# A change to a kernel

A Trainium2 kernel in raw Bass. Each change is traced through the code before it is run; then its result is given, and at the end why.

## The inputs

From the reference program:

~~~python
D_MODEL = 1024
BATCH = 1
SEQ = 1024
DEPTH = 2
DEC_BATCH = 8
DEC_SEQ = 4
PAST_LEN = 2048
PAGE_SIZE = 128
N_A = DEPTH // 2
N_B = DEPTH - N_A
POOL_WINDOWS = (2, 4, 8, 16)
N_POOL_GROUPS = len(POOL_WINDOWS)
W_A = 2 * D_MODEL
GW = W_A // N_POOL_GROUPS
POOL_BUF = max(POOL_WINDOWS) - 1
HEAD_DIM = 64
N_HEADS = D_MODEL // HEAD_DIM
W_B = N_HEADS * HEAD_DIM
Q_BLOCK = 128
EPS = 1e-6
NEG = -1e30
F_BIAS_CENTER = 3.0
kernel_name = 'yoco_pool_forgetting_attention_step'
_drawn_inputs = setup_inputs
def setup_inputs(seed: int = 0) -> dict:
    key = jax.random.key(seed)
    ks = jax.random.split(key, 24)
    f32 = jnp.float32
    n_pages = PAST_LEN // PAGE_SIZE
    n_used = DEC_BATCH * n_pages
    n_phys = n_used + n_used // 4
    nrm = lambda k, s, sc: jax.random.normal(k, s, f32) * sc
    page_table = jax.random.permutation(ks[0], n_phys)[:n_used].reshape(DEC_BATCH, n_pages).astype(jnp.int32)
    kv_w = jnp.concatenate([
        nrm(ks[1], (D_MODEL, 2 * W_B), D_MODEL ** -0.5),
        nrm(ks[2], (D_MODEL, N_HEADS), 0.1 * D_MODEL ** -0.5)], axis=1)
    return {
        'x_prompt': nrm(ks[3], (BATCH, SEQ, D_MODEL), 1.0),
        'x_sample': nrm(ks[4], (DEC_BATCH, DEC_SEQ, D_MODEL), 1.0),
        'state_pool': nrm(ks[5], (N_A, DEC_BATCH, POOL_BUF, W_A), 1.0),
        'cache_k': nrm(ks[6], (n_phys, PAGE_SIZE, N_HEADS, HEAD_DIM), 1.0),
        'cache_v': nrm(ks[7], (n_phys, PAGE_SIZE, N_HEADS, HEAD_DIM), 1.0),
        'cache_logf': jax.nn.log_sigmoid(F_BIAS_CENTER + nrm(ks[8], (n_phys, PAGE_SIZE, N_HEADS), 0.5)),
        'page_table': page_table,
        'c_prompt': nrm(ks[9], (BATCH, D_MODEL), 1.0),
        'c_sample': nrm(ks[10], (DEC_BATCH, D_MODEL), 1.0),
        'ada_w': nrm(ks[11], (DEPTH, D_MODEL, 3 * D_MODEL), 0.5 * D_MODEL ** -0.5),
        'ada_b': nrm(ks[12], (DEPTH, 3 * D_MODEL), 0.02),
        'pre_g': 1.0 + nrm(ks[13], (DEPTH, D_MODEL), 0.05),
        'post_g': 1.0 + nrm(ks[14], (DEPTH, D_MODEL), 0.05),
        'a_in_w': nrm(ks[15], (N_A, D_MODEL, 2 * W_A), D_MODEL ** -0.5),
        'a_grp_w': nrm(ks[16], (N_A, N_POOL_GROUPS, GW, GW), GW ** -0.5),
        'a_scale': 1.0 + nrm(ks[17], (N_A, W_A), 0.1),
        'a_out_w': nrm(ks[18], (N_A, W_A, D_MODEL), W_A ** -0.5),
        'kv_g': 1.0 + nrm(ks[19], (D_MODEL,), 0.05),
        'kv_w': kv_w,
        'f_b': F_BIAS_CENTER + nrm(ks[20], (N_HEADS,), 0.5),
        'b_in_w': nrm(ks[21], (N_B, D_MODEL, 2 * W_B), D_MODEL ** -0.5),
        'b_out_w': nrm(ks[22], (N_B, W_B, D_MODEL), W_B ** -0.5),
    }
def setup_inputs(seed=0):
    import zlib
    import numpy as np
    out = dict(_drawn_inputs(seed))
    spreads = {}
    factors = {'cache_logf': 3.233, 'post_g': 2.787}
    for name, (base, spread) in spreads.items():
        noise = np.random.default_rng([zlib.crc32(name.encode()), seed]).standard_normal(out[name].shape)
        drawn = base * np.exp(spread * noise) if base else spread * noise
        out[name] = __import__('jax').numpy.asarray(drawn.astype(out[name].dtype))
    for name, factor in factors.items():
        out[name] = (out[name] * factor).astype(out[name].dtype)
    return out
~~~

## The kernel

This version passes the check below. Parts that the changes do not touch are left out, as marked.

~~~python
from contextlib import ExitStack
import concourse.bass as bass
from concourse import mybir
ALU = mybir.AluOpType
ACT = mybir.ActivationFunctionType
AX_X = mybir.AxisListType.X
F32 = mybir.dt.float32
F32R = mybir.dt.float32r
I32 = mybir.dt.int32
P = 128
D = 1024
KD = D // P
SEQ = 1024
QB = SEQ // P
NB = 8
NT = 4
NS = NB * NT
T = SEQ + NS
TT = QB + 1
NCH = 3
CH = T // NCH
W_A = 2 * D
KA = W_A // P
WINDOWS = (2, 4, 8, 16)
NG = len(WINDOWS)
GT = KA // NG
HIST = max(WINDOWS) - 1
SEG = HIST + NT
UW = HIST + SEQ + NB * SEG
NCOND = 1 + NB
NH = 16
HD = 64
NP = NH // 2
# ... lines 34 to 37 left out
EPS = 1e-6
NEG = -1e30
BANK = 512
RAW = 2
SPL = 2
# ... lines 43 to 48 stand in the diff
def stream_weights(sp, w, jobs):
    for j, src in enumerate(jobs):
        stream_weight(sp, w, j, src)
def stream_weight(sp, w, j, src):
    if j >= RAW:
        sp.wait_ge(w["split"], j - RAW + 1)
    sp.dma_start(w["raw"][:, j % RAW, 0:src.shape[1], 0:src.shape[2]], src).then_inc(
        w["landed"][j % RAW], 16)
def split_first_high(act, w, src):
    kt = src.shape[1]
    act.wait_ge(w["landed"][0], 16)
    act.copy(w["hi"][:, 0, 0:kt, :], w["raw"][:, 0, 0:kt, :]).then_inc(w["hi_ready"], 1)
def split_first_low(dve, w, src):
    kt = src.shape[1]
    dve.wait_ge(w["hi_ready"], 1)
    dve.tensor_tensor(w["lo"][:, 0, 0:kt, :], w["raw"][:, 0, 0:kt, :], w["hi"][:, 0, 0:kt, :].bitcast(F32),
                      ALU.subtract).then_inc(w["split"], 1)
def split_weights(pool, w, jobs):
    pool.wait_ge(w["split"], 1)
    for j, src in enumerate(jobs):
        if j == 0:
            continue
        kt = src.shape[1]
        raw, hi, lo = (w[n][:, j % r, 0:kt, :] for n, r in (("raw", RAW), ("hi", SPL), ("lo", SPL)))
        pool.wait_ge(w["landed"][j % RAW], 16 * (j // RAW + 1))
        if j >= SPL:
            pool.wait_ge(w["used"], j - SPL + 1)
# ... lines 76 to 81 stand in the diff
    for k in range(kt):
        if moving_ready is not None:
            pe.wait_ge(moving_ready, k0 + k + 1)
        for s, (wt, act) in enumerate(((hi, act_hi), (hi, act_lo), (lo, act_hi))):
# ... lines 86 to 93 left out
def build(nc, x_prompt, x_sample, state_pool, cache_k, cache_v, cache_logf, page_table, c_prompt,
# ... lines 95 to 99 left out
    base = (nc.sbuf_base + 31) // 32 * 32
    top = nc.sbuf_usable_end // 32 * 32
    size = {F32: 4, F32R: 4, I32: 4}
    class Arena:
        def __init__(self, at):
            self.at = at
        def take(self, name, shape, dt=F32):
            n = size[dt]
            for d in shape[1:]:
                n *= d
            t = nc.alloc_sbuf_tensor_at(name, shape, dt, offset=self.at)
            self.at = (self.at + n + 31) // 32 * 32
            assert self.at <= top, (name, self.at - top)
            return t
    stage_sems = []
    def sem(name):
        stage_sems.append(nc.alloc_semaphore(name))
        return stage_sems[-1]
# ... lines 118 to 121 left out
    def end_stage():
        nc.clear_and_free_semaphores(list(stage_sems))
        stage_sems.clear()
        nc.all_engine_barrier()
    def scratch(name, shape):
        return nc.dram_tensor(name, shape, F32, kind="Internal").ap()
    gate_d = scratch("gate_d", (2, NCOND, D))
# ... lines 129 to 136 left out
    x_p = x_prompt.rearrange("a (t p) d -> p (a t) d", p=P)
    x_s = x_sample.rearrange("b t d -> (b t) d")
# ... lines 139 to 146 left out
    def w_tiles(mat, k0, kt, n0, n):
        return mat[k0 * P:(k0 + kt) * P, n0:n0 + n].rearrange("(k p) n -> p k n", p=P)
    keep = Arena(base)
    ident = keep.take("ident", [P, P])
    modA = keep.take("modA", [P, 2, KD, NCOND])
    modB = keep.take("modB", [P, 2, KD, NCOND])
    kvg = keep.take("kvg", [P, KD])
    asc = keep.take("asc", [P, KA])
# ... lines 155 to 158 left out
    act_at = keep.at
    actH = keep.take("actH", [P, KA, T], F32R)
    actL_at = keep.at
    actL = keep.take("actL", [P, KA, T], F32R)
    free = keep.at
# ... lines 164 to 167 left out
    ps = ctx.enter_context(nc.psum_tensor("ps", [P, 8, BANK], F32))
    acc = [ps[:, 0:3, :], ps[:, 3:6, :]]
# ... lines 170 to 174 left out
            "landed": [sem(f"w_landed_{tag}{i}") for i in range(RAW)],
            "hi_ready": sem(f"w_hi_ready_{tag}"),
            "split": sem(f"w_split_{tag}"),
            "used": sem(f"w_used_{tag}"),
        }
    def chainer(name):
        s, n = sem(name), [0]
        def link(eng, ins):
            n[0] += 1
            ins.then_inc(s, 1)
            eng.wait_ge(s, n[0])
        return link
# ... lines 187 to 196 stand in the diff
            self.full = sem(f"full_{tag}")
            self.rounds = [(g, k) for g in range(QB // 4) for k in range(KD)]
        def parts(self, lo, hi):
            nt = len(self.targets)
            for n in range(lo, hi):
# ... lines 202 to 204 left out
        def pe(self, pe, x_tok, x_ready, x_count, lo=0, hi=None):
            nt, hi = len(self.targets), len(self.rounds) if hi is None else hi
            for n in range(lo, hi):
                g, k = self.rounds[n]
                pe.wait_ge(x_ready, x_count(4 * g + 3))
# ... lines 210 to 216 stand in the diff
            if hi < n:
                return
# ... lines 219 to 225 stand in the diff
            for m, k0, A, B, g, k, n in self.parts(0, len(self.rounds)):
                act.wait_ge(self.full, m + 1)
                act.copy(actH[:, k0 + k, g * BANK:(g + 1) * BANK], self.tmp[:, m % self.TMP, :]).then_inc(self.high, 1)
        def low_part(self, eng, m, k0, g, k):
            cols = slice(g * BANK, (g + 1) * BANK)
            eng.wait_ge(self.high, m + 1)
            eng.tensor_tensor(actL[:, k0 + k, cols], self.tmp[:, m % self.TMP, :],
                              actH[:, k0 + k, cols].bitcast(F32), ALU.subtract).then_inc(self.low[m % 2], 1)
        def pool(self, pool, lo=0, hi=None):
            for m, k0, A, B, g, k, n in self.parts(lo, len(self.rounds) if hi is None else hi):
                if m % 2:
                    self.low_part(pool, m, k0, g, k)
        def dve(self, dve, link, lo=0, hi=None):
            tmp, hi = self.tmp, len(self.rounds) if hi is None else hi
# ... lines 240 to 246 stand in the diff
                    ins = dve.tensor_scalar(t, src, A[:, k, 0:1], B[:, k, 0:1], ALU.mult, ALU.add)
                else:
                    ins = dve.tensor_scalar(t, src, A[:, k:k + 1], None, ALU.mult)
                ins.then_inc(self.full, 1)
# ... lines 251 to 255 left out
            self.low_part(dve, m - 2, *every[m - 2])
            dve.wait_ge(self.low[0], m // 2)
# ... lines 258 to 264 stand in the diff
                v = t.rearrange("p (k b t) -> p k b t", k=KD, b=NB)
                s4 = src.rearrange("p (k b t) -> p k b t", k=KD, b=NB)
                for k in range(KD):
                    if B is not None:
                        bc = A[:, k, 1:NCOND].unsqueeze(2).broadcast_to([P, NB, NT])
                        ins = dve.tensor_tensor(v[:, k], s4[:, k], bc, ALU.mult)
                    else:
                        ins = dve.tensor_scalar(v[:, k], s4[:, k], A[:, k:k + 1], None, ALU.mult)
                link(dve, ins)
                if B is not None:
                    for k in range(KD):
                        bc = B[:, k, 1:NCOND].unsqueeze(2).broadcast_to([P, NB, NT])
                        ins = dve.tensor_tensor(v[:, k], v[:, k], bc, ALU.add)
# ... lines 278 to 449 stand in the diff
            c0 = gr * GT * P
            for i in range(GT):
                jobs.append(w_tiles(a_in_w[0], 0, KD, c0 + i * P, P))
                kinds.append(("u", gr, i))
            for i0 in range(0, GT, 2):
                for i in (i0, i0 + 1):
                    jobs.append(w_tiles(a_in_w[0], 0, KD, W_A + c0 + i * P, P))
                    kinds.append(("z", gr, i))
# ... lines 458 to 517 stand in the diff
                    if j >= 2:
                        act.wait_ge(s_pout[j % 2], 32 * (j // 2))
                    act.copy(po_p[:, j % 2], ps[0:HIST, 7, 0:P]).then_inc(s_pkfree, 1)
                    act.copy(po_s[:, j % 2], ps[0:NB * HIST, 7, P:2 * P]).then_inc(s_pkfree, 1)
                    act.wait_ge(s_pkfree, 2 * (j + 1))
                    c = slice(j * P, (j + 1) * P)
                    act.dma_start(pool_prompt[0, 0, :, c], po_p[:, j % 2]).then_inc(s_pout[j % 2], 16)
                    act.dma_start(pool_sample[0].rearrange("b r c -> (b r) c")[:, c],
                                  po_s[:, j % 2]).then_inc(s_pout[j % 2], 16)
# ... lines 527 to 529 left out
                for n, (kind, gr, i) in enumerate(kinds):
                    j = gr * GT + i
                    A = acc[n % 2]
# ... lines 533 to 536 left out
                    if kind == "u":
# ... lines 538 to 547 left out
                        act.copy(actH[:, PH + i, :], pooled[:, :]).then_inc(s_ph, 1)
                        late_u.append(j)
                    else:
                        if j >= 2:
                            act.wait_ge(s_g, j - 1)
                        act.activation(as_thirds(sz[:, j % 2]), thirds(A), ACT.Silu).then_inc(s_sz, 1)
                    while late_u and (late_u[0] < j or kind != "u"):
# ... lines 555 to 568 stand in the diff
                    j = gr * GT + i
# ... lines 570 to 578 stand in the diff
                        while step < size_w:
                            lo = 2 * step - 1
                            link(dve, dve.tensor_tensor(win[:, at, lo:UW], src[:, lo:UW], src[:, lo - step:UW - step], ALU.add))
                            src, ws, at, step = win[:, at], W_s[at], 1 - at, 2 * step
# ... lines 583 to 601 left out
                        dve.tensor_tensor(actL[:, PH + i, :], pooled[:, :], actH[:, PH + i, :].bitcast(F32),
                                          ALU.subtract).then_inc(s_pl, 1)
                    elif kind == "m":
                        dve.wait_ge(w["used"], n + 1)
                        dve.wait_ge(s_sz, j + 1)
                        if j >= 2:
                            dve.wait_ge(s_gout[j % 2], 16 * (j // 2))
# ... lines 609 to 614 stand in the diff
            self.turned = sem(f"rows_turned_{tag}")
            self.read = sem(f"rows_read_{tag}")
        def pe(self, pe, m, src):
            for q, tiles in enumerate(self.PARTS):
                c = 3 * m + q
                bank = 6 + c % 2
                if c >= 2:
                    pe.wait_ge(self.read, c - 1)
                for i in tiles:
                    r = rows_of(i)
                    mm = pe.transpose(ps[0:r, bank, (i % 4) * P:(i % 4 + 1) * P],
                                      src[:, i * P:i * P + r], ident[:, :])
                mm.then_inc(self.turned, 1)
        def dve(self, dve, m, dst):
            for q, tiles in enumerate(self.PARTS):
                bank = 6 + (3 * m + q) % 2
                dve.wait_ge(self.turned, 3 * m + q + 1)
                r = rows_of(tiles[0])
                dve.tensor_copy(dst[0:r, tiles[0]:tiles[-1] + 1, :],
                                ps[0:r, bank, 0:len(tiles) * P].rearrange("p (i n) -> p i n", n=P)).then_inc(self.read, 1)
# ... lines 635 to 651 left out
        def bank(self, g, k):
            return 2 * ((3 * g + 2) % 4) + k % 2
        def pe(self, pe, g, k, x_tok, x_ready):
            nt, q = len(self.targets), g * KD + k
            pe.wait_ge(x_ready, 3 * (g + 1))
            if k >= 2:
                pe.wait_ge(self.full, nt * (q - 1))
            tiles = [t for t in TOKEN_GROUPS[g] if t < QB]
            for i in range(len(tiles)):
                mm = pe.transpose(ps[:, self.bank(g, k), i * P:(i + 1) * P], x_tok[:, i, k * P:(k + 1) * P], ident[:, :])
            mm.then_inc(self.turned, 1)
# ... lines 663 to 669 left out
        def act(self, act, g):
            n = self.cols(g).stop - self.cols(g).start
            for m, slot, A, B, k in self.parts(g):
                act.wait_ge(self.full, m + 1)
                act.copy(actH[:, slot, self.cols(g)], self.tmp[:, m % 4, 0:n]).then_inc(self.high, 1)
# ... lines 675 to 679 left out
        def pool(self, pool, g):
            for m, slot, A, B, k in self.parts(g):
                if self.lower[m][0] == 1:
                    self.low_part(pool, g, m, slot)
# ... lines 684 to 738 left out
        junk = Arena(postg_at).take(f"junk_{tag}", [P, D])
        tmp = a.take(f"tmp_{tag}", [P, 4, 3 * P])
        ss = a.take(f"ss_{tag}", [P, 2, TT])
        rstd = a.take(f"rstd_{tag}", [P, 2, TT])
        jobs = [mat[k * P:(k + 1) * P, :].rearrange("p (a n) -> p a n", a=KD) for g in TOKEN_GROUPS for k in range(nk)]
        s_in = [sem(f"s_in_{tag}{i}") for i in range(4)]
        s_high, s_low = sem(f"s_high_{tag}"), sem(f"s_low_{tag}")
        s_g, s_gs, s_G, s_init = (sem(f"{n}_{tag}") for n in ("s_gin", "s_gsin", "s_G", "s_init"))
        s_x = [sem(f"s_x{i}_{tag}") for i in range(3)]
        s_y, s_ya, s_yd = (sem(f"{n}_{tag}") for n in ("s_y", "s_ya", "s_yd"))
        s_ss, s_ss2, s_var, s_std = (sem(f"{n}_{tag}") for n in ("s_ss", "s_ss2", "s_var", "s_std"))
        s_scaled, s_new, s_xn, s_out = sem(f"s_scaled_{tag}"), sem(f"s_new_{tag}"), sem(f"s_xn_{tag}"), s_xout[layer]
        link = chainer(f"dve_chain_{tag}")
        normed = GroupTranspose(tag, targets, tmp) if targets else None
        each = 2 if targets else 1
# ... lines 754 to 779 left out
            def _(pool):
                split_weights(pool, w, jobs)
                if normed:
                    normed.pool(pool, len(TOKEN_GROUPS) - 1)
# ... lines 784 to 918 left out
        kinds = [("k", p) for p in range(NP)] + [(x, p) for x in "vqz" for p in range(NP)]
# ... lines 920 to 922 left out
        jobs = [w_tiles(col[x][0], 0, KD, col[x][1] + p * P, NH if x == "f" else P) for x, p in kinds]
        tiles = [x for x in kinds if x[0] != "f"]
# ... lines 925 to 933 left out
        link, alink = chainer("dve_chain4"), chainer("act_chain4")
        rows = TokenRows("c")
        outs_before = {}
        count = [0, 0]
# ... lines 938 to 964 left out
            def _(pool):
                split_weights(pool, w, jobs)
# ... lines 967 to 1061 left out
    def stage_attention():
        a = Arena(act_at)
        HG, QUAD = 4, 32
# ... lines 1065 to 1148 left out
        s_c, s_ones = sem("s_cst5"), sem("s_ones5")
# ... lines 1150 to 1153 left out
        s_PT, s_PTe, s_O, s_gate = (sem(n) for n in ("s_PT", "s_PTe", "s_O", "s_gate"))
# ... lines 1155 to 1159 left out
        link, plink = chainer("dve_chain5"), chainer("pool_chain5")
# ... lines 1161 to 1172 left out
        with nc.Block() as block:
# ... lines 1174 to 1501 left out
            def _(dve):
# ... lines 1503 to 1582 left out
                for s in range(STEPS):
# ... lines 1584 to 1595 left out
                    if work:
# ... lines 1597 to 1600 left out
                        elif what == "sample":
                            dve.wait_ge(s_side, sides_before[s] + 1)
                            o4 = ps[:, 6, 0:GC].rearrange("p (c q i t) -> p c q i t", c=2, q=HG, t=NT)
                            for c in range(2):
                                for h in range(2):
                                    rows, at = slice(h * HD, (h + 1) * HD), slice(n * NT, (n + 1) * NT)
                                    ins = dve.tensor_tensor(ogs[rows, c::2, at], o4[rows, c, :, 2 * c + h, :],
# ... lines 1608 to 1622 left out
                        dve.tensor_reduce(dstat[:, r % 2, 0:1], pmax[:, r % 2, 0:NGR + 1], AX_X, ALU.max,
                                          negate=True).then_inc(s_dmax, 1)
# ... lines 1625 to 1633 stand in the diff
    end_stage()
    stage_projections()
    end_stage()
# ... lines 1637 to 1645 left out
def kernel(**inputs):
# ... lines 1647 to 1652 left out
    for name in _INS:
        a = _np.ascontiguousarray(inputs[name])
        arrays[f"in_{name}_dram"] = a
        args.append(nc.dram_tensor(f"in_{name}_dram", a.shape, _mybir.dt.from_np(a.dtype), kind="ExternalInput").ap())
    for i, shape in enumerate(_OUTS):
        args.append(nc.dram_tensor(f"out_{i}_dram", shape, _mybir.dt.float32, kind="ExternalOutput").ap())
# ... lines 1659 to 1661 left out
~~~

## The check

Each version is built for the chip and then run in the instruction-level simulator with its race detector on. The run must end, and the outputs must be finite and agree with the reference within bounds. A version can fail by a data race, a semaphore race, a deadlock, NaN or inf, wrong values, a read of memory that it has not written, or a refusal by the build. The simulator fills memory that was never written with NaN and refuses most reads of bytes that still belong to an earlier tile.

## Change 1, to the kernel above

~~~diff
--- before.py
+++ after.py
@@ -43,6 +43,7 @@
 XR = 3
 KR = 3
 VR = 4
+QUAD = 32
 TOKEN_GROUPS = ((0, 1, 2), (3, 4, 5), (6, 7, 8))
 def rows_of(i):
     return P if i < QB else NS
@@ -76,6 +77,16 @@
         pool.tensor_copy(hi, raw).then_inc(w["hi_ready"], 1)
         pool.wait_ge(w["hi_ready"], j + 1)
         pool.tensor_tensor(lo, raw, hi.bitcast(F32), ALU.subtract).then_inc(w["split"], 1)
+def split_range(pool, w, jobs, lo, hi):
+    for j in range(lo, hi):
+        kt = jobs[j].shape[1]
+        raw, high, low = (w[n][:, j % r, 0:kt, :] for n, r in (("raw", RAW), ("hi", SPL), ("lo", SPL)))
+        pool.wait_ge(w["landed"][j % RAW], 16 * (j // RAW + 1))
+        if j >= SPL:
+            pool.wait_ge(w["used"], j - SPL + 1)
+        pool.tensor_copy(high, raw).then_inc(w["hi_ready"], 1)
+        pool.wait_ge(w["hi_ready"], j + 1)
+        pool.tensor_tensor(low, raw, high.bitcast(F32), ALU.subtract).then_inc(w["split"], 1)
 def product(pe, w, j, kt, acc, act_hi, act_lo, k0, first=True, last=True, moving_ready=None):
     pe.wait_ge(w["split"], j + 1)
     hi, lo = w["hi"], w["lo"]
@@ -187,10 +198,13 @@
     def b_t(ap):
         return ap[:, :, 1:NCOND].unsqueeze(3).broadcast_to([P, KD, NB, NT])
     class NormedTranspose:
-        BANKS = 4
+        BANKS = 2
         TMP = 4
+        def bank(self, n):
+            return 6 + n % self.BANKS
         def __init__(self, tag, targets, tmp):
             self.targets, self.tmp = targets, tmp
+            self.done = sem(f"done_{tag}")
             self.turned = sem(f"turned_{tag}")
             self.high = sem(f"high_{tag}")
             self.low = [sem(f"low{i}_{tag}") for i in range(2)]
@@ -210,7 +224,7 @@
                 if n >= self.BANKS:
                     pe.wait_ge(self.full, nt * (n - self.BANKS + 1))
                 for i in range(4):
-                    mm = pe.transpose(ps[:, n % self.BANKS, i * P:(i + 1) * P],
+                    mm = pe.transpose(ps[:, self.bank(n), i * P:(i + 1) * P],
                                       x_tok[:, 4 * g + i, k * P:(k + 1) * P], ident[:, :])
                 mm.then_inc(self.turned, 1)
             n = len(self.rounds)
@@ -219,7 +233,7 @@
             pe.wait_ge(x_ready, x_count(QB))
             pe.wait_ge(self.full, nt * (n - self.BANKS + 1))
             for k in range(KD):
-                mm = pe.transpose(ps[:, n % self.BANKS, k * NS:(k + 1) * NS],
+                mm = pe.transpose(ps[:, self.bank(n), k * NS:(k + 1) * NS],
                                   x_tok[0:NS, QB, k * P:(k + 1) * P], ident[0:NS, 0:NS])
             mm.then_inc(self.turned, 1)
         def act(self, act):
@@ -240,7 +254,7 @@
             every = [(k0, g, k) for _, k0, _, _, g, k, _ in self.parts(0, len(self.rounds))]
             for m, k0, A, B, g, k, n in self.parts(lo, hi):
                 dve.wait_ge(self.turned, n + 1)
-                src, t = ps[:, n % self.BANKS, :], tmp[:, m % self.TMP, :]
+                src, t = ps[:, self.bank(n), :], tmp[:, m % self.TMP, :]
                 if m >= self.TMP:
                     dve.wait_ge(self.low[m % 2], (m - self.TMP) // 2 + 1)
                 if B is not None:
@@ -258,7 +272,7 @@
             dve.wait_ge(self.low[1], m // 2)
             n = len(self.rounds)
             dve.wait_ge(self.turned, n + 1)
-            src = ps[:, n % self.BANKS, 0:KD * NS]
+            src = ps[:, self.bank(n), 0:KD * NS]
             t = tmp[:, 0, 0:KD * NS]
             for k0, A, B in self.targets:
                 hi, lo = (x[:, k0:k0 + KD, SEQ:T] for x in (actH, actL))
@@ -278,172 +292,45 @@
                     link(dve, ins)
                 t3 = t.rearrange("p (k n) -> p k n", k=KD)
                 link(dve, dve.tensor_copy(hi, t3))
-                link(dve, dve.tensor_tensor(lo, t3, hi.bitcast(F32), ALU.subtract))
-    def stage_conditioning():
-        a = Arena(free)
-        crow = a.take("crow", [NCOND, D])
-        srow = a.take("srow", [NCOND, D])
-        scT = a.take("scT", [P, KD, NCOND])
-        adab = a.take("adab", [NCOND, 2, BANK])
-        mrow = a.take("mrow", [NCOND, 2, BANK])
-        preg = a.take("preg", [P, 2, KD])
-        x_tok = a.take("x_tok1", [P, TT, D])
-        junk = a.take("junk1", [P, D])
-        ss = a.take("ss1", [P, TT])
-        rstd = a.take("rstd1", [P, TT])
-        tmp = a.take("tmp1", [P, 4, BANK])
-        adaw = Arena(actL_at + KD * T * 4).take("adaw", [P, 2, KD, BANK])
-        chunks = [(l, n) for l in range(2) for n in range(3 * D // BANK)]
-        s_c, s_small, s_x = sem("s_c"), sem("s_small"), sem("s_x")
-        s_aw = [sem(f"s_aw{i}") for i in range(2)]
-        s_ab = [sem(f"s_ab{i}") for i in range(2)]
-        s_gate = [sem(f"s_gate{i}") for i in range(2)]
-        s_const, s_id = sem("s_const"), sem("s_id")
-        s_silu, s_cT, s_scT = sem("s_silu"), sem("s_cT"), sem("s_scT")
-        s_m, s_mrow, s_mT, s_mod = sem("s_m"), sem("s_mrow"), sem("s_mT"), sem("s_mod")
-        s_ss_init = sem("s_ss_init")
-        s_ss, s_var, s_std, s_xn = sem("s_ss"), sem("s_var"), sem("s_std"), sem("s_xn")
-        link = chainer("dve_chain1")
-        alink = chainer("act_chain1")
-        normed = NormedTranspose("l0", [(0, modA[:, 0], modB[:, 0])], tmp)
-        GATE = 2 * D // BANK
-        FIRST = GATE
-        def rounds_after(j):
-            each = len(normed.rounds) // (len(chunks) - FIRST)
-            return (j - FIRST) * each, (j - FIRST + 1) * each
-        with nc.Block() as block:
-            @block.sync
-            def _(sp):
-                sp.dma_start(crow[0:1, :], c_prompt).then_inc(s_c, 16)
-                sp.dma_start(crow[1:NCOND, :], c_sample).then_inc(s_c, 16)
-                with nc.allow_non_contiguous_dma(reason="small per-channel vectors"):
-                    sp.dma_start(preg[:, :, :], pre_g.rearrange("l (k p) -> p l k", p=P)).then_inc(s_small, 16)
-                    sp.dma_start(kvg[:, :], kv_g.rearrange("(k p) -> p k", p=P)).then_inc(s_small, 16)
-                    sp.dma_start(asc[:, :], a_scale.rearrange("a (k p) -> p (a k)", p=P)).then_inc(s_small, 16)
-                for j, (l, n) in enumerate(chunks):
-                    if j >= 2:
-                        sp.wait_ge(s_m, j - 1)
-                        sp.wait_ge(s_mrow, j - 1)
-                    sp.dma_start(adaw[:, j % 2], w_tiles(ada_w[l], 0, KD, n * BANK, BANK)).then_inc(s_aw[j % 2], 16)
-                    sp.dma_start(adab[:, j % 2], ada_b[l:l + 1, n * BANK:(n + 1) * BANK].broadcast_to(
-                        [NCOND, BANK])).then_inc(s_ab[j % 2], 16)
-                    if j == 1:
-                        sp.dma_start(x_tok[:, 0:QB, :], x_p).then_inc(s_x, 16)
-                        sp.dma_start(x_tok[0:NS, QB, :], x_s).then_inc(s_x, 16)
-            @block.gpsimd
-            def _(pool):
-                pool.memset(ident[:, :], 0.0).then_inc(s_id, 1)
-                pool.wait_ge(s_id, 1)
-                pool.affine_select(out=ident[:, :], in_=ident[:, :], compare_op=ALU.not_equal, fill=1.0,
-                                   base=0, pattern=[[-1, P]], channel_multiplier=1).then_inc(s_const, 1)
-                for j, (l, n) in enumerate(chunks):
-                    if n >= GATE:
-                        pool.wait_ge(s_mrow, j + 1)
-                        pool.dma_start(gate_d[l, :, (n - GATE) * BANK:(n - GATE + 1) * BANK],
-                                       mrow[:, j % 2]).then_inc(s_gate[j % 2], 16)
-                    if j >= FIRST:
-                        normed.pool(pool, *rounds_after(j))
-                pool.wait_ge(s_gate[0], 32)
-                pool.wait_ge(s_gate[1], 32)
-            @block.scalar
-            def _(act):
-                act.wait_ge(s_c, 32)
-                act.activation(srow[:, :], crow[:, :], ACT.Silu).then_inc(s_silu, 1)
-                act.wait_ge(s_x, 32)
-                act.wait_ge(s_ss_init, 1)
-                for i in range(TT):
-                    r = rows_of(i)
-                    if i:
-                        act.wait_ge(s_ss, i)
-                    act.activation(junk[0:r, :], x_tok[0:r, i, :], ACT.Square,
-                                   accum_out=ss[0:r, i:i + 1]).then_inc(s_ss, 1)
-                act.wait_ge(s_var, 1)
-                act.activation(rstd[:, :], rstd[:, :], ACT.Sqrt).then_inc(s_std, 1)
-                normed.act(act)
-            @block.tensor
-            def _(pe):
-                pe.wait_ge(s_silu, 1)
-                pe.wait_ge(s_const, 1)
-                for k in range(KD):
-                    mm = pe.transpose(ps[:, 4, k * NCOND:(k + 1) * NCOND], srow[:, k * P:(k + 1) * P],
-                                      ident[0:NCOND, 0:NCOND])
-                mm.then_inc(s_cT, 1)
-                pe.wait_ge(s_scT, 1)
-                turned = 0
-                for j, (l, n) in enumerate(chunks):
-                    pe.wait_ge(s_aw[j % 2], 16 * (j // 2 + 1))
-                    if j >= 2:
-                        pe.wait_ge(s_mrow, j - 1)
-                    for k in range(KD):
-                        mm = pe.matmul(ps[0:NCOND, 6 + j % 2, :], scT[:, k, :], adaw[:, j % 2, k, :],
-                                       start=(k == 0), stop=(k == KD - 1))
-                    mm.then_inc(s_m, 1)
-                    if n < GATE:
-                        pe.wait_ge(s_mrow, j + 1)
-                        if turned:
-                            pe.wait_ge(s_mod, turned)
-                        for i in range(BANK // P):
-                            mm = pe.transpose(ps[:, 5, i * NCOND:(i + 1) * NCOND],
-                                              mrow[:, j % 2, i * P:(i + 1) * P], ident[0:NCOND, 0:NCOND])
-                        mm.then_inc(s_mT, 1)
-                        turned += 1
-                    if j >= FIRST:
-                        normed.pe(pe, x_tok, s_xn, lambda i: i + 1, *rounds_after(j))
-            @block.vector
-            def _(dve):
-                dve.memset(ss[:, :], 1.0).then_inc(s_ss_init, 1)
-                dve.wait_ge(s_cT, 1)
-                dve.tensor_copy(scT[:, :, :], ps[:, 4, 0:KD * NCOND].rearrange("p (k c) -> p k c", k=KD)).then_inc(s_scT, 1)
-                turned = 0
-                gates = [0, 0]
-                for j, (l, n) in enumerate(chunks):
-                    dve.wait_ge(s_m, j + 1)
-                    dve.wait_ge(s_ab[j % 2], 16 * (j // 2 + 1))
-                    if gates[j % 2]:
-                        dve.wait_ge(s_gate[j % 2], 16 * gates[j % 2])
-                    if turned:
-                        dve.wait_ge(s_mT, turned)
-                    dve.tensor_tensor(mrow[:, j % 2], ps[0:NCOND, 6 + j % 2, :], adab[:, j % 2], ALU.add).then_inc(s_mrow, 1)
-                    if n >= GATE:
-                        gates[j % 2] += 1
-                    else:
-                        turned += 1
-                        dve.wait_ge(s_mT, turned)
-                        for i in range(BANK // P):
-                            k = (n % 2) * (BANK // P) + i
-                            src = ps[:, 5, i * NCOND:(i + 1) * NCOND]
-                            if n < D // BANK:
-                                ins = dve.tensor_copy(modB[:, l, k, :], src)
-                            else:
-                                if turned == 3 and i == 0:
-                                    dve.wait_ge(s_small, 48)
-                                ins = dve.tensor_scalar(modA[:, l, k, :], src, 1.0, preg[:, l, k:k + 1], ALU.add, ALU.mult)
-                        ins.then_inc(s_mod, 1)
-                    if j == FIRST - 1:
-                        dve.wait_ge(s_ss, TT)
-                        dve.tensor_scalar(rstd[:, :], ss[:, :], 1.0 / D, EPS, ALU.mult, ALU.add).then_inc(s_var, 1)
-                        dve.wait_ge(s_std, 1)
-                        link(dve, dve.reciprocal(rstd[:, :], rstd[:, :]))
-                        for i in range(TT):
-                            r = rows_of(i)
-                            dve.tensor_scalar(x_tok[0:r, i, :], x_tok[0:r, i, :], rstd[0:r, i:i + 1], None,
-                                              ALU.mult).then_inc(s_xn, 1)
-                        dve.wait_ge(s_mod, turned)
-                    if j >= FIRST:
-                        normed.dve(dve, link, *rounds_after(j))
-    def stage_pooling():
+                dve.tensor_tensor(lo, t3, hi.bitcast(F32), ALU.subtract).then_inc(self.done, 1)
+    def stage_entry():
         a = Arena(free)
         w = weight_ring("a", a)
+        x_tok = Arena(a.at).take("x_tok1", [P, TT, D])
         U = a.take("U", [P, 2, UW])
         win = a.take("win", [P, 2, UW])
         pooled = a.take("pooled", [P, T])
         sz = a.take("sz", [P, 2, T])
         g = a.take("g", [P, 2, T])
-        hist = Arena(actL_at + (KD + GT) * T * 4).take("hist", [NB * HIST, W_A])
         pk = a.take("pk", [P, 2, HIST + NB * HIST])
         po_p = a.take("po_p", [HIST, 2, P])
         po_s = a.take("po_s", [NB * HIST, 2, P])
         inv = a.take("inv", [P, HIST])
+        scT = a.take("scT", [P, KD, QUAD])
+        preg = a.take("preg", [P, 2, KD])
+        ss = a.take("ss1", [P, TT])
+        rstd = a.take("rstd1", [P, TT])
+        SLOT = T * 4
+        b = Arena(act_at + KD * SLOT)
+        hist = b.take("hist", [NB * HIST, W_A])
+        b = Arena(act_at + (KD + 2) * SLOT)
+        crow = b.take("crow", [NCOND, D])
+        b = Arena(act_at + (KD + 3) * SLOT)
+        srow = b.take("srow", [NCOND, D])
+        tmp = Arena(actL_at + KD * SLOT).take("tmp1", [P, 4, BANK])
+        junk = Arena(actL_at + (KD + 2) * SLOT).take("junk1", [P, D])
+        b = Arena(act_at + (KD + GT) * SLOT)
+        ada = [b.take(f"ada{i}", [P, 4 * BANK]) for i in range(2)]
+        ada.append(Arena(actL_at + (KD + GT) * SLOT).take("ada2", [P, 4 * BANK]))
+        histT = Arena(actL_at + (KD + GT + 2) * SLOT).take("histT", [P, KA, NB * HIST])
+        COLS = ([(0, 0), (0, BANK), (0, 2 * BANK), (0, 3 * BANK)],
+                [(0, 2 * D), (0, 2 * D + BANK), (1, 2 * D), (1, 2 * D + BANK)],
+                [(1, 0), (1, BANK), (1, 2 * BANK), (1, 3 * BANK)])
+        items = [(n, k) for n in range(3) for k in range(KD + 1)]
+        landings, count = [], [0, 0, 0]
+        for r, (n, k) in enumerate(items):
+            count[r % 3] += 64 if k == KD else 32 if n == 1 else 16
+            landings.append(count[r % 3])
         PH = KD
         jobs, kinds = [], []
         for gr in range(NG):
@@ -458,60 +345,195 @@
                 for i in (i0, i0 + 1):
                     jobs.append(w_tiles(a_grp_w[0, gr], 0, GT, i * P, P))
                     kinds.append(("m", gr, i))
-        s_hist, s_inv, s_pad = sem("s_hist"), sem("s_inv"), sem("s_pad")
-        s_hT, s_hU = sem("s_hT"), sem("s_hU")
+        PIECE = {(4 if n < KD else 9) + 2 * n: KD + 1 + n + n // KD for n in range(2 * KD)}
+        BIAS = {20: 1, 41: 2}
+        s_c, s_small, s_hist = sem("s_c"), sem("s_small"), sem("s_hist")
+        s_x = [sem(f"s_x{i}") for i in range(3)]
+        s_ad = [sem(f"s_ad{i}") for i in range(3)]
+        s_const, s_id, s_inv, s_pad = sem("s_const"), sem("s_id"), sem("s_inv"), sem("s_pad")
+        s_silu, s_cT, s_scT = sem("s_silu"), sem("s_cT"), sem("s_scT")
+        s_ak, s_mrow, s_mT, s_mod, s_gates = sem("s_ak"), sem("s_mrow"), sem("s_mT"), sem("s_mod"), sem("s_gates")
+        s_ss_init, s_ss, s_var, s_std, s_xn = (sem(n) for n in ("s_ss_init", "s_ss", "s_var", "s_std", "s_xn"))
+        s_hT, s_hc, s_hU = sem("s_hT"), sem("s_hc"), sem("s_hU")
         s_U = sem("s_U")
         s_pooled, s_ph, s_pl = sem("s_pooled"), sem("s_ph"), sem("s_pl")
         s_pk, s_pkT, s_pkfree = sem("s_pk"), sem("s_pkT"), sem("s_po")
         s_sz, s_g = sem("s_sz"), sem("s_g")
         s_gout = [sem(f"s_gout{i}") for i in range(2)]
-        link = chainer("dve_chain2")
+        link, plink = chainer("dve_chain1"), chainer("pool_chain1")
+        normed = NormedTranspose("l0", [(0, modA[:, 0], modB[:, 0])], tmp)
+        HALF = len(normed.rounds) // 2
         U_s = [U[:, i, HIST + SEQ:UW].rearrange("p (b s) -> p b s", s=SEG) for i in range(2)]
         W_s = [win[:, i, HIST + SEQ:UW].rearrange("p (b s) -> p b s", s=SEG) for i in range(2)]
+        X3 = (range(0, 3), range(3, 6), range(6, 9))
         with nc.Block() as block:
             @block.sync
             def _(sp):
-                sp.dma_start(hist[:, :], state_pool[0].rearrange("b r c -> (b r) c")).then_inc(s_hist, 16)
-                stream_weights(sp, w, jobs)
+                def condition(r):
+                    n, k = items[r]
+                    if r >= 3:
+                        was, wk = items[r - 3]
+                        if wk < KD:
+                            sp.wait_ge(s_ak, was * KD + wk + 1)
+                        elif was == 0:
+                            sp.wait_ge(s_mT, 1)
+                        else:
+                            sp.wait_ge(s_gates, 64)
+                    buf, landed = ada[r % 3], s_ad[r % 3]
+                    if k == KD:
+                        for q, (l, c) in enumerate(COLS[n]):
+                            sp.dma_start(buf[q * QUAD:q * QUAD + NCOND, 0:BANK],
+                                         ada_b[l:l + 1, c:c + BANK].broadcast_to([NCOND, BANK])).then_inc(landed, 16)
+                    elif n == 1:
+                        for l in range(2):
+                            sp.dma_start(buf[:, l * D:(l + 1) * D], ada_w[l][k * P:(k + 1) * P, 2 * D:3 * D]).then_inc(landed, 16)
+                    else:
+                        l = COLS[n][0][0]
+                        sp.dma_start(buf[:, :], ada_w[l][k * P:(k + 1) * P, 0:2 * D]).then_inc(landed, 16)
+                sp.dma_start(crow[0:1, :], c_prompt).then_inc(s_c, 16)
+                sp.dma_start(crow[1:NCOND, :], c_sample).then_inc(s_c, 16)
+                for r in range(3):
+                    condition(r)
+                with nc.allow_non_contiguous_dma(reason="small per-channel vectors"):
+                    sp.dma_start(preg[:, :, :], pre_g.rearrange("l (k p) -> p l k", p=P)).then_inc(s_small, 16)
+                    sp.dma_start(kvg[:, :], kv_g.rearrange("(k p) -> p k", p=P)).then_inc(s_small, 16)
+                    sp.dma_start(asc[:, :], a_scale.rearrange("a (k p) -> p (a k)", p=P)).then_inc(s_small, 16)
+                for r in range(3, KD + 1):
+                    condition(r)
+                for n, src in enumerate(jobs):
+                    stream_weight(sp, w, n, src)
+                    if n + 4 in PIECE:
+                        r = PIECE[n + 4]
+                        condition(r)
+                        if items[r][1] == KD - 1:
+                            condition(r + 1)
             @block.gpsimd
             def _(pool):
+                pool.memset(ident[:, :], 0.0).then_inc(s_id, 1)
+                pool.wait_ge(s_id, 1)
+                pool.affine_select(out=ident[:, :], in_=ident[:, :], compare_op=ALU.not_equal, fill=1.0,
+                                   base=0, pattern=[[-1, P]], channel_multiplier=1).then_inc(s_const, 1)
+                pool.memset(scT[:, :, :], 0.0).then_inc(s_const, 1)
                 for t in range(HIST):
                     pool.memset(inv[:, t:t + 1], 1.0 / (t + 1)).then_inc(s_inv, 1)
+                split_range(pool, w, jobs, 0, 2)
+                normed.pool(pool)
+                pool.wait_ge(normed.turned, len(normed.rounds) + 1)
                 for i in range(2):
                     pool.memset(U[:, i, 0:HIST], 0.0).then_inc(s_pad, 1)
                     pool.memset(win[:, i, :], 0.0).then_inc(s_pad, 1)
-                split_weights(pool, w, jobs)
+                split_range(pool, w, jobs, 2, len(jobs))
             @block.tensor
             def _(pe):
+                def condition(r):
+                    n, k = items[r]
+                    pe.wait_ge(s_ad[r % 3], landings[r])
+                    for q in range(4):
+                        mm = pe.matmul(ps[q * QUAD:(q + 1) * QUAD, 4 if n == 0 else 6, :], scT[:, k, :],
+                                       ada[r % 3][:, q * BANK:(q + 1) * BANK], start=k == 0, stop=k == KD - 1)
+                    mm.then_inc(s_ak, 1)
+                def turn_condition(n):
+                    pe.wait_ge(s_mrow, n + 1)
+                    r = n * (KD + 1) + KD
+                    for i in range(BANK // P):
+                        mm = pe.transpose(ps[:, 5 if n == 0 else 6, i * P:(i + 1) * P], ada[r % 3][:, i * P:(i + 1) * P],
+                                          ident[:, :])
+                    mm.then_inc(s_mT, 1)
                 def finish_tile(j):
                     pe.wait_ge(s_pk, j + 1)
                     if j:
                         pe.wait_ge(s_pkfree, 2 * j)
                     pe.transpose(ps[0:HIST, 7, 0:P], pk[:, j % 2, 0:HIST], ident[:, :])
                     pe.transpose(ps[0:NB * HIST, 7, P:2 * P], pk[:, j % 2, HIST:], ident[:, :]).then_inc(s_pkT, 1)
+                pe.wait_ge(s_silu, 1)
+                pe.wait_ge(s_const, 2)
+                for k in range(KD):
+                    mm = pe.transpose(ps[:, 5, k * NCOND:(k + 1) * NCOND], srow[:, k * P:(k + 1) * P],
+                                      ident[0:NCOND, 0:NCOND])
+                mm.then_inc(s_cT, 1)
+                pe.wait_ge(s_scT, 1)
+                for r in range(4):
+                    condition(r)
                 pe.wait_ge(s_hist, 16)
-                late = None
+                for m in range(4):
+                    for i in range(4):
+                        j = 4 * m + i
+                        mm = pe.transpose(ps[:, m, i * NB * HIST:(i + 1) * NB * HIST], hist[:, j * P:(j + 1) * P],
+                                          ident[0:NB * HIST, 0:NB * HIST])
+                    mm.then_inc(s_hT, 1)
+                for r in range(4, KD):
+                    condition(r)
+                normed.pe(pe, x_tok, s_xn, lambda i: i + 1, 0, 2)
+                turn_condition(0)
+                normed.pe(pe, x_tok, s_xn, lambda i: i + 1, 2, HALF)
+                def step(n, c, k):
+                    for p, (wt, act) in enumerate((("hi", actH), ("hi", actL), ("lo", actH))):
+                        mm = pe.matmul(acc[n][:, c, 0:CH], w[wt][:, n, k, :], act[:, k, c * CH:(c + 1) * CH],
+                                       start=k == 0 and p == 0, stop=k == KD - 1 and p == 2)
+                    return mm
+                pe.wait_ge(s_hc, 4)
+                pe.wait_ge(s_mod, 1)
+                pe.wait_ge(w["split"], 2)
+                for k in range(KD):
+                    normed.pe(pe, x_tok, s_xn, lambda i: i + 1, HALF + k, HALF + k + 1)
+                    pe.wait_ge(normed.low[k % 2], k // 2 + 1)
+                    step(0, 0, k)
+                    step(1, 0, k)
+                for n in range(2):
+                    for k in range(KD):
+                        m = HALF + k
+                        pe.wait_ge(normed.low[m % 2], m // 2 + 1)
+                        step(n, 1, k)
+                pe.wait_ge(normed.done, 1)
+                for n in range(2):
+                    for k in range(KD):
+                        mm = step(n, 2, k)
+                    mm.then_inc(w["used"], 1)
+                late = 1
                 for n, (kind, gr, i) in enumerate(kinds):
                     j = gr * GT + i
-                    if kind == "u":
-                        if j:
-                            pe.wait_ge(s_hU, j)
-                        pe.transpose(ps[:, 6, 0:NB * HIST], hist[:, j * P:(j + 1) * P],
-                                     ident[0:NB * HIST, 0:NB * HIST]).then_inc(s_hT, 1)
-                    if n >= 2:
-                        was, gw, iw = kinds[n - 2]
-                        pe.wait_ge({"u": s_U, "z": s_sz, "m": s_g}[was], gw * GT + iw + 1)
+                    if n < 2:
+                        continue
+                    was, gw, iw = kinds[n - 2]
+                    pe.wait_ge({"u": s_U, "z": s_sz, "m": s_g}[was], gw * GT + iw + 1)
                     if kind == "m":
                         pe.wait_ge(s_pl, (gr + 1) * GT)
                         product(pe, w, n, GT, acc[n % 2], actH, actL, PH)
                     else:
                         product(pe, w, n, KD, acc[n % 2], actH, actL, 0)
+                    if n == 2:
+                        finish_tile(0)
                     if late is not None:
                         finish_tile(late)
                     late = j if kind == "u" else None
+                    if n in PIECE:
+                        if PIECE[n] == 2 * (KD + 1):
+                            pe.wait_ge(s_mrow, 2)
+                        condition(PIECE[n])
+                    if n == 43:
+                        turn_condition(2)
             @block.scalar
             def _(act):
-                split_first_high(act, w, jobs[0])
+                for q, tiles in enumerate(X3):
+                    full = [i for i in tiles if i < QB]
+                    act.dma_start(x_tok[:, full[0]:full[-1] + 1, :], x_p[:, full[0]:full[-1] + 1, :]).then_inc(s_x[q], 16)
+                act.dma_start(x_tok[0:NS, QB, :], x_s).then_inc(s_x[2], 16)
+                act.dma_start(hist[:, :], state_pool[0].rearrange("b r c -> (b r) c")).then_inc(s_hist, 16)
+                act.wait_ge(s_c, 32)
+                act.activation(srow[:, :], crow[:, :], ACT.Silu).then_inc(s_silu, 1)
+                act.wait_ge(s_ss_init, 1)
+                for q, tiles in enumerate(X3):
+                    act.wait_ge(s_x[q], 32 if q == 2 else 16)
+                    for i in tiles:
+                        r = rows_of(i)
+                        if i:
+                            act.wait_ge(s_ss, i)
+                        act.activation(junk[0:r, :], x_tok[0:r, i, :], ACT.Square,
+                                       accum_out=ss[0:r, i:i + 1]).then_inc(s_ss, 1)
+                    act.wait_ge(s_var, q + 1)
+                    at = slice(tiles[0], tiles[-1] + 1)
+                    act.activation(rstd[:, at], rstd[:, at], ACT.Sqrt).then_inc(s_std, 1)
+                normed.act(act)
                 late_u, late_g = [], []
                 def finish_tile(j):
                     act.wait_ge(s_pkT, j + 1)
@@ -555,14 +577,60 @@
                         finish_tile(late_u.pop(0))
                     while late_g and late_g[0] < j - 1:
                         store_g(late_g.pop(0))
+                    if gr == 1 and kind == "z" and i == GT - 1:
+                        act.wait_ge(s_mrow, 2)
+                        r = 2 * KD + 1
+                        for q, (l, c) in enumerate(COLS[1]):
+                            act.dma_start(gate_d[l, :, c - 2 * D:c - 2 * D + BANK],
+                                          ada[r % 3][q * QUAD:q * QUAD + NCOND, 0:BANK]).then_inc(s_gates, 16)
                 for j in late_g:
                     store_g(j)
+                act.wait_ge(s_gates, 64)
                 for i in range(2):
                     act.wait_ge(s_gout[i], 16 * KA // 2)
                     act.wait_ge(s_pout[i], 32 * KA // 2)
             @block.vector
             def _(dve):
-                split_first_low(dve, w, jobs[0])
+                def add_bias(n):
+                    r = n * (KD + 1) + KD
+                    row = ada[r % 3][:, 0:BANK]
+                    dve.wait_ge(s_ak, KD * (n + 1))
+                    dve.wait_ge(s_ad[r % 3], landings[r])
+                    dve.tensor_tensor(row, ps[:, 4 if n == 0 else 6, :], row, ALU.add).then_inc(s_mrow, 1)
+                def modulation(n, l):
+                    m = ps[:, 5 if n == 0 else 6, :].rearrange("p (i q r) -> p q i r", i=4, q=4)
+                    dve.wait_ge(s_mT, l + 1)
+                    if l == 0:
+                        dve.wait_ge(s_small, 48)
+                    dve.tensor_copy(modB[:, l].rearrange("p (q i) r -> p q i r", q=2), m[:, 0:2, :, 0:NCOND])
+                    for q in range(2):
+                        k = slice(4 * q, 4 * q + 4)
+                        ins = dve.scalar_tensor_tensor(
+                            out=modA[:, l, k, :], in0=m[:, 2 + q, :, 0:NCOND], scalar=1.0,
+                            in1=preg[:, l, k].unsqueeze(2).broadcast_to([P, 4, NCOND]), op0=ALU.add, op1=ALU.mult)
+                    ins.then_inc(s_mod, 1)
+                dve.memset(ss[:, :], 1.0).then_inc(s_ss_init, 1)
+                dve.wait_ge(s_cT, 1)
+                dve.wait_ge(s_const, 2)
+                dve.tensor_copy(scT[:, :, 0:NCOND], ps[:, 5, 0:KD * NCOND].rearrange("p (k c) -> p k c", k=KD)).then_inc(s_scT, 1)
+                for q, tiles in enumerate(X3):
+                    v = rstd[:, tiles[0]:tiles[-1] + 1]
+                    dve.wait_ge(s_ss, tiles[-1] + 1)
+                    dve.tensor_scalar(v, ss[:, tiles[0]:tiles[-1] + 1], 1.0 / D, EPS, ALU.mult, ALU.add).then_inc(s_var, 1)
+                    dve.wait_ge(s_std, q + 1)
+                    link(dve, dve.reciprocal(v, v))
+                    for i in tiles:
+                        r = rows_of(i)
+                        dve.tensor_scalar(x_tok[0:r, i, :], x_tok[0:r, i, :], rstd[0:r, i:i + 1], None,
+                                          ALU.mult).then_inc(s_xn, 1)
+                for m in range(4):
+                    dve.wait_ge(s_hT, m + 1)
+                    dve.tensor_copy(histT[:, 4 * m:4 * m + 4, :].rearrange("p j r -> p (j r)"),
+                                    ps[:, m, 0:4 * NB * HIST]).then_inc(s_hc, 1)
+                add_bias(0)
+                modulation(0, 0)
+                dve.wait_ge(s_mod, 1)
+                normed.dve(dve, link)
                 dve.wait_ge(s_inv, HIST)
                 dve.wait_ge(s_pad, 4)
                 for n, (kind, gr, i) in enumerate(kinds):
@@ -570,9 +638,10 @@
                     u = U[:, j % 2]
                     if kind == "u":
                         size_w = WINDOWS[gr]
-                        dve.wait_ge(s_hT, j + 1)
+                        if j >= 2:
+                            dve.wait_ge(s_pk, j - 1)
                         dve.tensor_copy(U_s[j % 2][:, :, 0:HIST],
-                                        ps[:, 6, 0:NB * HIST].rearrange("p (b r) -> p b r", b=NB)).then_inc(s_hU, 1)
+                                        histT[:, j, :].rearrange("p (b r) -> p b r", b=NB)).then_inc(s_hU, 1)
                         dve.wait_ge(s_hU, j + 1)
                         dve.wait_ge(s_U, j + 1)
                         src, step, at = u, 1, 0
@@ -609,6 +678,10 @@
                         dve.scalar_tensor_tensor(out=as_thirds(g[:, j % 2]), in0=thirds(acc[n % 2]),
                                                  scalar=asc[:, j:j + 1], in1=as_thirds(sz[:, j % 2]),
                                                  op0=ALU.mult, op1=ALU.mult).then_inc(s_g, 1)
+                    if n in BIAS:
+                        add_bias(BIAS[n])
+                    if n == 44:
+                        modulation(2, 1)
     class TokenRows:
         PARTS = (range(0, 4), range(4, 8), range(8, 9))
         def __init__(self, tag):
@@ -1625,9 +1698,7 @@
                     if 0 <= r < NB and s % UN == 3:
                         dve.wait_ge(s_dexp, r + 1)
                         dve.reciprocal(dstat[:, r % 2, 2:3], dstat[:, r % 2, 1:2]).then_inc(s_dinv, 1)
-    stage_conditioning()
-    end_stage()
-    stage_pooling()
+    stage_entry()
     end_stage()
     stage_token_out(0, a_out_w[0], 2 * KD, g_d, lambda t: x_p[:, t, :] if t < QB else x_s,
                     [(0, kvg, None), (KD, modA[:, 1], modB[:, 1])])
~~~

### Trace

1. Hunks in order.
- Global `QUAD = 32`.
- `split_range` added: `landed`, `hi_ready`, `split`, `used`.
- `NormedTranspose`: banks 0-3 become 6-7; new `done` semaphore.
- `stage_conditioning` and `stage_pooling` merge into `stage_entry`: overlaid buffers `x_tok`, `hist`, `crow`, `srow`, `tmp`, `junk`, `ada[3]`, `histT`; tables `items`, `landings`, `PIECE`, `BIAS`; all five engine programs.
- Pooling's DVE loop reads `histT` instead of bank 6; bias and modulation added.
- One stage call replaces two.

2. Layout. A slot is 1056*4 = 4224 bytes.
- actH: `hist` 8192 bytes in slots 8-9, `crow` in 10, `srow` in 11, `ada[0..1]` 16384 in 12-15.
- actL: `tmp` 8192 in 8-9, `junk` in 10, `ada2` in 12-13, `histT` 7680 in 14-15.
- Normed data is in slots 0-7 and pooled data in 8-11, so no live pair overlaps by placement.
- Added up, `free` holds 24576 + 19072 + 4224 + 16896 + 1088 + 2048 + 64 + 1216 = 69184 bytes, which is 1216 above the old pooling stage. Known `keep` plus actH and actL is 136928, so the sum is 206112. Against about 208 KiB, 6880 bytes remain for left-out lines 155-158 and the base. The total cannot be closed, but growth is small.

3. `x_tok` takes 36864 bytes from the start of `U`: U, win, pooled, sz and part of g. Can a pool memset of `U` hit a live `x_tok`? Pool waits `normed.turned` 17, which is 16 rounds plus the sample round, the last PE read. ACT's first `U` write follows job 0's matmuls, which follow those transposes on PE. DVE waits `s_pad` 4. Closed.

4. Condition ring: 27 items, `r % 3`; biases at r = 8, 17, 26, all in `ada[2]`. For r=3 SP waits `s_ak` 1. r=8 waits 6, so r=5 is consumed. r=11 replaces the bias of r=8 after `s_mT` 1; r=20 replaces r=17 after `s_gates` 64. `landings` for ring 2: 16, 32, 96, then 32 for each of r=11 and r=14, 64 for r=17. Each wait is the full total, and r+3 is not issued before r is read, so no later DMA can fill the count. Closed.

5. Condition matmuls write `ps[q*32:(q+1)*32, 4 or 6, :]` with M = 32. Four groups share a bank with `start` each. The Trainium skill's PSUM page makes the cleared bits per bank and 32-partition quadrant, so they do not clear each other. Columns 9-31 of `scT` come from pool's memset, and DVE and PE wait `s_const` 2. All 128 rows of the sum are therefore finite. Bias DMAs write only 9 rows of each 32; the other rows hold old `ada_w` data, finite and ignored by `0:NCOND`.

6. `modulation`: the column of a transpose is i*128 + 32q + r, matching `(i q r)`. q = 0,1 go to `modB` with k = 4q+i; q = 2,3 become (m+1)*preg in `modA`, as the removed code computed. One operand is PSUM, the other SBUF. `s_small` 48 is waited first. `COLS[2]` gives layer 1, and `s_mT` 2 is its wait.

7. Banks at the start. cT is in 5 (read before `s_scT`), condition 0 in 4, hist in 0-3, normed in 6-7. `step(0,c)` writes banks 0,1,2 and `step(1,c)` banks 3,4,5. Before them PE waits `s_hc` 4 and `s_mod` 1, after DVE's reads of 0-5. Normed round n waits `full` n-1, so round n-2, same bank, is read. The final round n=16 on bank 6 waits 15, covering round 14. Closed.

8. Inputs of `step`. c=0 covers columns 0:352, all in group 0; m=k is awaited on `low[k%2]` at k//2+1. c=1 covers 352:704 and waits m=8+k. c=2 covers 704:1056 and waits `done`. `done` rests on DVE's last subtraction. The sample transposes run inside k=7, because `hi` = 16 is not below n = 16. The three passes match `product`.

9. Does the start deadlock? SP holds weights behind r=8, which needs `s_ak` 6. Job 1 is behind `condition(9)`, which needs 7. PE issues conditions 0-7 before any normed work, needing only `hist`, `s_silu`, `s_const` and `s_scT`. Pool splits jobs 0 and 1 and then serves odd low parts. DVE's `add_bias(0)` needs `s_ak` 8. PE's first two rounds need no `full`, and `turn_condition(0)` then gets `s_mrow`. ACT is in `normed.act`. No cycle.

10. Pieces in the loop. Keys 4..18 map to r=9..16, and 25..39 to 18..25. SP issues r at job key-4 and waits for r-3 at PE step key-6, two jobs behind the one just issued. First: r=12 at job 6 waits `s_ak` 9, PE n=4. The tight case is r=17 at job 14, waiting 14, which PE reaches at n=14; job 14 is already issued. Last: r=26 at job 35 waits 22, PE n=35, also issued. r=20 at job 25 waits the gate store at ACT n=21, which needs DVE's `add_bias(1)` after n=20 and `s_ak` 16 from PE n=18. All go forward.

11. Bank 6 in the loop. r=9 starts at n=4, after `done`. r=18 at n=25 waits `s_mrow` 2, so DVE's read is over. `add_bias(2)` at 41 waits `s_ak` 24 from PE n=39. `turn_condition(2)` at n=43 waits `s_mrow` 3, and DVE reads at 44 after `s_mT` 2. Closed.

12. `finish_tile` is now shifted: at n=2 PE runs tile 0, then 1. ACT at n=1 waits `s_pkT` 1, which follows product 2; that needs only `s_U` 1 and split 3, both independent of the wait. Tile 1 needs `s_pk` 2 from DVE after `s_U` 2 and `s_pkfree` 2 from ACT's tile 0. Could DVE overwrite `pk[0]` for j=2 before PE reads it? `s_U` 3 comes from ACT after its `s_pkT` 1 wait. For j=3, `s_U` 4 follows `s_pkT` 2. The writing lines of `pk` are left out, but this order holds before them if they follow the printed `s_U` wait.

13. Removed `s_hT` waits. The per-tile hist read from bank 6 is gone. `histT` is written and read by DVE; the VectorE page warns that the drain alone does not make that safe. Here PE waits `s_hc` 4 before rounds 8 and up, and DVE waits `turned` 9 and above, so the copies are known to be complete. The old `s_hT` also implied earlier `pk` work; `dve.wait_ge(s_pk, j - 1)` replaces it for `U_s`.

14. Overlays reused by pooling. `hist` and `srow` are read by PE before its job-0 matmuls; ACT writes actH 8-11 after those. `tmp` readers of the 16 rounds are covered by DVE's waits on both `low` at 8, and the sample round's last read by PE's wait on `done`, which `used` and `s_U` carry back to DVE. `junk` is covered by `s_ss`. The last `s_mod` increment has no waiter, but DVE's later `s_g` is awaited by ACT, so it precedes the clear. ACT also awaits `s_gates` 64.

15. Weighing. No printed line gives a fault. The riskiest new access is pool's memset over the `x_tok` bytes, closed by `pool.wait_ge(normed.turned, len(normed.rounds) + 1)`. What remains uncertain is space in the unprinted `keep` lines and the unprinted `pk` and `U` lines. The forecast is a pass.

Verdict before the run: it passes the check (chance of passing: 82 in 100).

### Result

The version passed the check. It also gave the right result on a Trainium2 chip.

## Why change 1 passed

A near version deadlocked:

~~~text
DeadlockException: Deadlock detected!
simulate(): machine quiescent with 40 timeline(s) still parked — deadlock:
  core 0 I-187: parked on SemWait { wait: SyncWait { sync_type: semaphore, id: 132, ant_name: Some("s_gates"), wait_mode: sem_ge_imm, wait_value: Some(64), wait_reg: None }, receive_overhead_ns: 0 }
  core 0 I-2165: parked on SemWait { wait: SyncWait { sync_type: semaphore, id: 110, ant_name: Some("w_split_a"), wait_mode: sem_ge_imm, wait_value: Some(22), wait_reg: None }, receive_overhead_ns: 29 }
~~~

From that version to this one:

~~~diff
--- before.py
+++ after.py
@@ -346,6 +346,6 @@
                     jobs.append(w_tiles(a_grp_w[0, gr], 0, GT, i * P, P))
                     kinds.append(("m", gr, i))
-        PIECE = {4 + 2 * n: KD + 1 + n + n // KD for n in range(2 * KD)}
-        BIAS = {20: 1, 36: 2}
+        PIECE = {(4 if n < KD else 9) + 2 * n: KD + 1 + n + n // KD for n in range(2 * KD)}
+        BIAS = {20: 1, 41: 2}
         s_c, s_small, s_hist = sem("s_c"), sem("s_small"), sem("s_hist")
         s_x = [sem(f"s_x{i}") for i in range(3)]
@@ -511,5 +511,5 @@
                             pe.wait_ge(s_mrow, 2)
                         condition(PIECE[n])
-                    if n == 38:
+                    if n == 43:
                         turn_condition(2)
             @block.scalar
@@ -578,5 +578,5 @@
                     while late_g and late_g[0] < j - 1:
                         store_g(late_g.pop(0))
-                    if gr == 2 and kind == "u" and i == 0:
+                    if gr == 1 and kind == "z" and i == GT - 1:
                         act.wait_ge(s_mrow, 2)
                         r = 2 * KD + 1
@@ -681,5 +681,5 @@
                     if n in BIAS:
                         add_bias(BIAS[n])
-                    if n == 39:
+                    if n == 44:
                         modulation(2, 1)
     class TokenRows:
~~~

The riskiest place is the SP queue, which carries the weight stream and the condition pieces. `condition(20)` reuses the `ada` buffer whose biased gate rows ACT must store, so it runs `sp.wait_ge(s_gates, 64)`, and every later weight waits behind it.

In the near version, `4 + 2 * n` gave r=20 the key 24, so SP stopped after issuing job 20. ACT stored the gates only at `gr == 2 and kind == "u" and i == 0`, which is n=24. Reaching it needs products 21 to 24, whose weights SP had not issued. The message fits: I-187 waits for `s_gates` 64 (likely SP), and I-2165 waits for `w_split_a` 22, which is `pe.wait_ge(w["split"], j + 1)` for job 21 (likely PE).

Here `(4 if n < KD else 9) + 2 * n` gives r=20 the key 29, so SP stops only after job 25. The store follows n=21, after `act.wait_ge(s_mrow, 2)`. DVE supplies that through `add_bias(1)` at n=20, needing `s_ak` 16 from PE's n=18. All of that needs weights only up to job 21.

The rule, from code and message: whatever a queue waits for must not need work issued later on that queue. The new keys alone appear to break this cycle, and the earlier store adds margin (not run).

The trace in hindsight. Step 10 decided it: r=20 issued after job 25, gate store at ACT n=21.

Two statements are false, without effect on the outcome.
- Step 9: conditions 0-7 as "needing only `hist`, `s_silu`, `s_const` and `s_scT`". Each also runs `pe.wait_ge(s_ad[r % 3], landings[r])`; SP issues those loads before the weights.
- Step 10: "waits for r-3 at PE step key-6". For r=18 and r=19 this gives 19 and 21, but r=15 and r=16 run at 16 and 18. The pieces r=9 and r=10 wait for conditions run before the loop, and r=11 waits for `s_mT` 1.

Steps 2, 12 and 14 leaned on left-out lines. The result settles the open doubts about space and about the `pk` and `U` order for the check.

To carry over. When buffer refills are interleaved with a weight stream on one issuing queue, work out the job after which each refill waits, and check that the release it awaits needs no weight issued later on that queue.
